# A change to a kernel

A Trainium2 kernel in raw Bass. Each change is traced through the code before it is run; then its result is given, and at the end why.

## The inputs

From the reference program:

~~~python
D_MODEL = 1024
BATCH = 1
SEQ = 256
DEPTH = 2
GRID_W = 64
HEAD_DIM = 128
ATTN_WIDTH = D_MODEL
N_HEADS = ATTN_WIDTH // HEAD_DIM
N_KV_HEADS = 2
GROUP = N_HEADS // N_KV_HEADS
KV_WIDTH = N_KV_HEADS * HEAD_DIM
Q_BLOCK = 128
ROPE_THETA = 10000.0
ROPE_HALF = HEAD_DIM // 2
POOL_WINDOWS = (2, 4, 8, 16)
N_POOL_GROUPS = 4
POOL_WIDTH = D_MODEL // 2
POOL_GROUP_DIM = POOL_WIDTH // N_POOL_GROUPS
IN_COLS = ATTN_WIDTH + 2 * KV_WIDTH + POOL_WIDTH + 2 * D_MODEL
N_PEER_HEADS = 8
PEER_QUERY_DIM = 512
SUBKEY_DIM = PEER_QUERY_DIM // 2
N_KEYS = 128
N_EXPERTS = N_KEYS * N_KEYS
PEER_TOPK = 16
TOKEN_BLOCK = 128
N_ADA = 6
EPS = 1e-6
CTX_LEN = 256
N_HEADS_2 = 16
HEAD_DIM_2 = D_MODEL // N_HEADS_2
D_FF = 2816
N_MIXERS = 2
NA_KH_MAX = 8
NA_KW = 16
NA_QC = 16
NA_KBW = 2 * NA_KW
CONV_W = 3
ROPE_BASE = 10000.0
N_MOD = 9
N_NA_LAYERS = (DEPTH + N_MIXERS - 1) // N_MIXERS
N_CONV_LAYERS = DEPTH // N_MIXERS
DN_ALPHA = (2.0 * DEPTH) ** 0.25
LN_EPS = 1e-6
def setup_inputs(seed=0):
    out = dict(first_inputs(seed))
    for name, value in second_inputs(seed + 1).items():
        if name != "x":
            out[name + "_2"] = value
    return out
def setup_inputs(seed=0):
    import zlib
    import numpy as np
    out = dict(_drawn_inputs(seed))
    spreads = {}
    factors = {'ada_b': 3.935,
     'norm_mix_w': 3.745,
     'q_norm_w': 8.0,
     'k_norm_w': 8.0,
     'pool_scale': 4.09,
     'norm_ffn_w': 2.795,
     'ctx_2': 200.0,
     'ada_b_2': 4.44,
     'na_rpb_2': 64.0,
     'c_ctx_2': 8.0}
    for name, (base, spread) in spreads.items():
        noise = np.random.default_rng([zlib.crc32(name.encode()), seed]).standard_normal(out[name].shape)
        drawn = base * np.exp(spread * noise) if base else spread * noise
        out[name] = jnp.asarray(drawn.astype(out[name].dtype))
    for name, factor in factors.items():
        out[name] = (out[name] * factor).astype(out[name].dtype)
    return out
~~~

## The kernel

This version passes the check below. Parts that the changes do not touch are left out, as marked.

~~~python
from collections import namedtuple
import numpy as np
import concourse.bass as bass
from concourse import mybir
from concourse.alu_op_type import AluOpType as ALU
F32 = mybir.dt.float32
F32R = mybir.dt.float32r
U32 = mybir.dt.uint32
ACT = mybir.ActivationFunctionType
AX = mybir.AxisListType
P = 128
D = 1024
KT = D // P
T = 256
TT = T // P
DEPTH = 2
GRID_W = 64
EPS = 1e-6
HEADS, KV_HEADS, HEAD_DIM = 8, 2, 128
# ... lines 20 to 23 left out
PEER_HEADS, TOPK, KEYS = 8, 16, 128
# ... lines 25 to 27 left out
FF_TILES = 22
ROWS = T // GRID_W
NA_KW = 16
# ... lines 31 to 35 left out
BATCH = 4
TURN_AT, GATES_FROM = 57, 60
EXP_AT = (26, 53)
# ... lines 39 to 44 stand in the diff
    def put(stage, units, name, columns):
        assert len(units) == len(columns), (stage, len(units), len(columns))
        for k, column in zip(units, columns):
            out[stage, k] = (name, column)
    def rows_of(js):
        return [4 + 3 * j for j in js]
    def beside_layer(l, name, columns):
        put(f"w_in.{l}", (2, 3, 4, 6, 7, 8, 10, 11, 12, 14, 16, 18, 20, 23, 25, 30), name, columns[0:16])
        put(f"pool_o.{l}", range(1, POOL_GROUPS), name, columns[16:19])
        put(f"attn_o.{l}", (2,), name, columns[19:20])
        put(f"w_out.{l}", (1, 3, 5, 6), name, columns[20:24])
# ... lines 56 to 66 stand in the diff
    put("kv_ctx", (0, 1, 2, 3, 5, 7, 9), "fold2", two[69:76])
    put("qkv", (0, 1, 2, 3, 5, 7, 9, 11, 15, 17, 19, 21), "fold2", two[76:88])
    put("ffn.0.1", rows_of(range(21)), "fold2", two[88:109])
    put("ffn.1.0", rows_of(range(21)), "fold2", two[109:130])
    put("conv_in", range(1, 13, 2), "fold2", two[130:136])
# ... lines 72 to 117 left out
    for name, units, split, source, groups in rows:
# ... lines 119 to 127 left out
    folded = [unit for unit in order if unit[0].startswith("fold")]
    place = {unit: q for q, unit in enumerate(order)}
    out, s, r, g = {}, 0, 0, 0
    for name, units, split, source, groups in rows:
        before = ROW_UNITS if name.startswith("w_in") else 0
# ... lines 133 to 137 left out
    spans = dict(zip(starts, zip(starts.values(), ends)))
# ... lines 139 to 161 left out
    at, out = 0, {}
# ... lines 163 to 169 left out
    at, out = 0, {}
# ... lines 171 to 174 left out
class Steps:
    def __init__(self):
        self.n = 0
    def one(self):
# ... lines 179 to 182 left out
        self.at = {}
    def __call__(self, name, k=1):
        self.at[name] = self.at.get(name, 0) + k
        return self.at[name]
def build(nc, ctx, stream, columns, tables, x_in, ctx_in, rpb, c_rows, norm_rows, head_rows, h_spill, c_spill, gate_spill, out):
    stages, order, place, spans, folded_units, fold_at, _ = plan()
    fold_after = folds_after()
# ... lines 190 to 192 left out
    def sb(name, shape, dt=F32):
        return ctx.enter_context(nc.sbuf_tensor(name, shape, dt))
# ... lines 195 to 200 stand in the diff
    wh = sb("wh", [P, 4, HALF], F32R)
    wl = sb("wl", [P, 4, HALF], F32R)
    side_at = -(-nc.sbuf_base // 32) * 32
    side = sb("side", [P, 3072])
    AP_ = side[:, 0:2 * T].rearrange("p (n w) -> p n w", w=T)
    AG = side[:, 2 * T:4 * T].rearrange("p (n w) -> p n w", w=T)
    HV = side[:, 2 * T:6 * T].rearrange("p (n w) -> p n w", w=T)
# ... lines 208 to 215 stand in the diff
    c_query = side[:, 0:D].rearrange("p (n w) -> p n w", w=D // 2)
    c_ffn = side[:, :].rearrange("p (n w) -> p n w", w=6 * T)[:, :, 4 * T:6 * T]
    arena_at = -(-nc.sbuf_base // 32) * 32
    arena = sb("arena", [P, T * KEYS])
    def in_arena(name, shape, at, dt):
        return nc.alloc_sbuf_tensor_at(name, shape, dt, offset=arena_at + 4 * at)
# ... lines 222 to 226 left out
    mod1 = sb("mod1", [P, DEPTH, 48])
    mod2 = sb("mod2", [P, 72 * DEPTH + 40])
    def second_mod(l, a, b, side=0):
        at = 72 * DEPTH if side else 72 * l
        return mod2[:, at + a:at + b]
    scale = sb("scale", [P, KT])
# ... lines 233 to 239 stand in the diff
    CHUNKS = [(tt, half) for half in range(2) for tt in range(TT)]
    def tokens_of(c):
        tt, half = CHUNKS[c]
        return XT[:, tt, HALF * half:HALF * (half + 1)]
# ... lines 244 to 250 stand in the diff
        return arena[:, at:at + n * w].rearrange("p (n w) -> p n w", w=w)
    def spread(view, n):
        return view.unsqueeze(1).broadcast_to([P, n, view.shape[-1]])
    def column(name, k=0, n=1):
        at = col_at[name][0]
        return cols[:, at + k:at + k + n]
    gates = arena[:, :].rearrange("p (t j) -> p t j", j=KEYS)
    PROJ, SQ, QW, ROT, ROPED, RMS = 0, 8192, 10752, 13312, 15872, 18432
# ... lines 259 to 272 left out
    QT, KTL, KTC, TMP, VNAT = 16384, 18432, 22528, 26624, 28672
# ... lines 274 to 288 left out
    TOKEN_HEADS = QK_HEADS * HEAD_DIM
    HEAD_WEIGHTS = PROJ + TT * TOKEN_HEADS
    COS_Q, SIN_Q, COS_K, SIN_K = (POOLX + T * n for n in range(4))
    SQUARE_SUMS, HEAD_ROOTS, HEAD_INVERSES = RMS, RMS + 32, RMS + 64
    def heads_of(at, tt, keys=False):
        first = at + tt * TOKEN_HEADS
# ... lines 295 to 299 left out
    cos2_q, sin2_q = A(TAB2 + 2 * T, T), A(TAB2 + 3 * T, T)
    swap2 = A(TAB2 + 4 * T, P)
# ... lines 302 to 309 stand in the diff
    def turned_tile(n, o):
        return banks[((0, 2, 1, 3), (0, 2, 1, 3), (0, 1, 6, 7), (0, 2, 1, 3))[n][o // 2]][:, (o % 2) * T:(o % 2 + 1) * T]
    def gate_row(half):
        return arena[:, GATE_ROW + HALF * half:GATE_ROW + HALF * (half + 1)]
    def norm_row(n, which, half):
        at = NORM_ROWS[n] + D * which + HALF * half
        return arena[:, at:at + HALF]
    raw_ready = [sem(f"raw_ready{i}") for i in range(4)]
    hi_ready = sem("hi_ready")
    lo_ready = sem("lo_ready")
    halves_free = sem("halves_free")
# ... lines 321 to 328 left out
    c_loaded = sem("c_loaded")
    rows_loaded = sem("rows_loaded")
# ... lines 331 to 336 stand in the diff
    folded = sem("folded")
    mod_ready = sem("mod_ready")
# ... lines 339 to 375 left out
    choices_turned = sem("choices_turned")
    choices_copied = sem("choices_copied")
# ... lines 378 to 383 stand in the diff
    ctx_staged = [sem(f"ctx_staged{i}") for i in range(2)]
    row_high = sem("row_high")
    row_ready = sem("row_ready")
    onehots_free = sem("onehots_free")
    gate_banks_free = sem("gate_banks_free")
# ... lines 389 to 421 left out
    out_ready = sem("out_ready")
    OPENED = 2
# ... lines 424 to 429 stand in the diff
    def batches_of(u):
        return [b for b in range(BATCHES) if GATES_FROM + b == u]
    CTX_FROM = 103
# ... lines 433 to 437 left out
    def sum_closed(engine, st, half):
        engine.wait_ge(halves_free, SLOTS + 2 * (st.s + st.units - 1) + half + 1)
    @block.sync
    def _(sp):
        seen = Seen()
        def released(q):
            name, k = order[q]
            if name in fold_at:
                return folded, folds_by(name, k)
            st = stages[name]
            return (lo_ready, 2 * (st.s + k) + 2) if st.split else (raw_used, st.r + k + 1)
        def load(q):
            name, k = order[q]
            source = fold_at[name] if name in fold_at else stages[name].source
            if q >= 4:
                sp.wait_ge(*released(q - 4))
            sp.dma_start(raw[:, q % 4, :], stream[source + k, :, :]).then_inc(raw_ready[q % 4], 16)
        sp.dma_start(c_kept[:, :, :], c_rows[0, :, :].rearrange("p (n w) -> p n w", w=D // 2)).then_inc(c_loaded, 16)
        for q in range(FIRST_FOLDS + 2):
            load(q)
        def load_h(l, j):
            sp.dma_start(HV[:, j % 4, :], h_spill[j, :, :]).then_inc(h_loaded[j % 4], 16)
# ... lines 460 to 492 stand in the diff
                if q >= 4:
                    sp.wait_ge(*released(q - 4))
                sp.dma_start(raw[:, q % 4, :], stream[st.source + k, :, :]).then_inc(raw_ready[q % 4], 16)
            rounds = (st.units - 4) // 4
            if rounds > 0:
                per = 8 if st.split else 4
                with sp.Fori(0, rounds) as i:
                    for b in range(4):
                        q = st.q + 4 + b
                        s, v = released(q - 4)
                        sp.wait_ge(s, v + per * i)
                        sp.dma_start(raw[:, q % 4:q % 4 + 1, :],
                                     stream[bass.ds(st.source + 4 + b + 4 * i, 1), :, :]
                                     .rearrange("a p n -> p a n")).then_inc(raw_ready[q % 4], 16)
            for k in range(4 + 4 * max(rounds, 0), st.units):
                q = st.q + k
                sp.wait_ge(*released(q - 4))
                sp.dma_start(raw[:, q % 4, :], stream[st.source + k, :, :]).then_inc(raw_ready[q % 4], 16)
        for c, (tt, half) in enumerate(CHUNKS):
            sp.wait_ge(out_ready, c + 1)
            sp.dma_start(out[:, tt, HALF * half:HALF * (half + 1)], tokens_of(c)).then_inc(stored, 16)
        sp.wait_ge(stored, 16 * len(CHUNKS))
    @block.gpsimd
    def _(pool):
# ... lines 517 to 520 left out
        pool.memset(mean_d[:, :], 1.0 / D).then_inc(constants_set, 1)
# ... lines 522 to 524 left out
        pool.wait_ge(folded, FIRST_FOLDS)
        for n in range(2):
            pool.dma_start(c_rows_at[:, n * D:(n + 1) * D], c_rows[1 + n, :, :]).then_inc(rows_loaded, 16)
        for l in range(DEPTH):
            if l:
# ... lines 530 to 537 stand in the diff
            pool.dma_start(A(HEAD_WEIGHTS, 2 * HEAD_DIM), head_rows[l, :, :]).then_inc(head_rows_loaded, 16)
            if l == 0:
# ... lines 540 to 554 stand in the diff
            if k >= 2:
# ... lines 556 to 558 left out
        pool.wait_ge(gate_done, KEYS * DEPTH)
        pool.dma_start(c_ffn, c_spill[0, :, :].rearrange("p (n w) -> p n w", w=D // 2)).then_inc(ffn_c_loaded, 16)
        pool.wait_ge(space_free, DEPTH)
        pool.dma_start(tiles(CTX, KT), ctx_in).then_inc(tables_loaded, 16)
# ... lines 563 to 570 left out
        pool.tensor_scalar(tiles(CTX, KT), tiles(CTX, KT), ALPHA, None, ALU.mult).then_inc(view_ready, 1)
# ... lines 572 to 609 left out
    def _(act):
# ... lines 611 to 613 left out
        def hi(st, k, i=0, per=0):
            s, q = st.s + k, place[st.name, k]
            for half in range(2):
                if half == 0:
                    act.wait_ge(raw_ready[q % 4], 16 * (q // 4 + 1) + 4 * per * i)
                n = 2 * s + half
# ... lines 620 to 625 stand in the diff
            b = st.units if b is None else b
            def take(k, i, per):
                if evacuate is not None:
                    group_done(st, k, i, per)
                    bank = banks[OPENED + k] if opened and k < 2 else banks[4 + (st.g + k) % 2]
                    evacuate(k + per * i, bank, 2 + st.g + k + 1 + per * i)
            def step(k, i, per):
                hi(st, k + 1, i, per)
                take(k, i, per)
# ... lines 635 to 639 left out
            count = b - a - (b == st.units)
# ... lines 641 to 658 left out
        def to_arena(at, func=ACT.Copy, scale=1.0):
# ... lines 660 to 663 left out
        def pairs(st, nin, func, hooks=None, then=None, opened=False):
# ... lines 665 to 719 left out
        def operand(ks, source, shift=None, pair=first_pair):
# ... lines 721 to 736 left out
        def token_root(bank, func, dst, updates=0):
# ... lines 738 to 741 left out
        def copy_sum(st):
            for half in range(2):
                sum_closed(act, st, half)
                act.activation(token_sums[:, 0, HALF * half:HALF * (half + 1)], banks[half][:, :],
                               ACT.Copy).then_inc(sum_copied[0], 1)
        act.wait_ge(c_loaded, 16)
        act.activation(c_kept[:, :, :], c_kept[:, :, :], ACT.Silu).then_inc(c_ready, 1)
# ... lines 749 to 753 left out
        for l in range(DEPTH):
            take_table(ACT.Sqrt)
            squares(X, SQ, *((x_done, "x_done") if l else (None, None)))
            root(banks[6][:, 0:T], rms)
# ... lines 758 to 763 stand in the diff
            product(st, None, 2, 8)
            def square_heads(tt, bank, at, n):
                act.activation(A(SQ + tt * TOKEN_HEADS + at, n), bank[:, 0:n], ACT.Square).then_inc(head_squares, 1)
            def root_heads(n, at, width):
                act.wait_ge(head_sums, 6 * l + n)
                act.activation(A(HEAD_ROOTS + at, width), A(SQUARE_SUMS + at, width), ACT.Sqrt, bias=eps[:, 0:1],
                               scale=1.0 / HEAD_DIM).then_inc(head_rms, 1)
            def normed_heads(tt, heads):
                for h in heads:
                    source = banks[6 + tt][:, (h - HEADS) * P:(h - HEADS + 1) * P] if h >= HEADS else \
                        banks[2 * tt + h // 4][:, (h % 4) * P:(h % 4 + 1) * P]
                    act.activation(A(PROJ + tt * TOKEN_HEADS + h * P, P), source, ACT.Copy,
                                   scale=head_column(HEAD_INVERSES, tt, h)).then_inc(heads_normed, 1)
# ... lines 777 to 819 left out
            def exps(h):
# ... lines 821 to 823 left out
                for qb in range(TT):
                    if hh >= 2:
                        act.wait_ge(transposed, hh - 1)
                    act.activation(A(PR + (h % 2) * 512 + qb * T, T), banks[HEAD_BANKS[h % 4]][:, qb * T:(qb + 1) * T],
                                   ACT.Exp, bias=small[:, o + 2 + qb:o + 3 + qb], scale=softmax_scale,
                                   accum_out=small[:, o + 4 + qb:o + 5 + qb]).then_inc(exp_done, 1)
# ... lines 830 to 850 left out
            def square_tile(k, bank, released):
                act.wait_ge(group_free, released)
# ... lines 853 to 859 left out
            U, V = stages[f"expert_u.{l}"], stages[f"expert_v.{l}"]
            for c in range(4):
                if c == 3:
                    hi(U, 0)
                for tt in range(TT):
                    if tt == 0:
                        act.wait_ge(route_scores, seen("route_scores"))
                    else:
# ... lines 868 to 881 stand in the diff
                    row_highs(0)
# ... lines 883 to 918 stand in the diff
            if l == 0:
                copy_sum(V)
            hi(stages["ffn.0.0" if l else "w_in.1"], 1)
        ctx_tiles, modul, rms = tiles(CTX, KT), tiles(TMP, KT), A(RMS2, T)
# ... lines 923 to 929 left out
        def order_gate(n):
            act.wait_ge(gate_loaded, 32 * (n + 1))
            act.activation(A(GATE_ROW, D).rearrange("p (k w) -> p k w", w=P),
                           A(GATE_SPREAD, D).rearrange("p (w k) -> p k w", k=KT), ACT.Copy).then_inc(gate_ready, 1)
        def token_statistics(n):
            for c in range(len(CHUNKS)):
                act.wait_ge(local_mean, len(CHUNKS) * n + c + 1)
                act.activation(A(SQUARED + HALF * c, HALF), tokens_of(c), ACT.Square, bias=stat(LOCAL + c),
                               accum_out=stat(SPREAD + c)).then_inc(spread_ready, 1)
            act.wait_ge(variance_ready, n + 1)
            act.activation(stat(DEVIATION, TT), stat(VARIANCE, TT), ACT.Sqrt, bias=eps[:, 0:1],
                           scale=1.0 / D).then_inc(deviation_ready, 1)
        def boundary(n):
            token_statistics(n)
            act.wait_ge(inverse_ready, n + 1)
            part = XT[:, 0, T:D]
# ... lines 946 to 979 left out
        st = stages["kv_ctx"]
# ... lines 981 to 993 left out
        product(st, None, 15, 16, then=stages["qkv"])
        values(st, 2)
        st = stages["qkv"]
        product(st, to_arena(QT), 0, 16)
        product(st, None, 16, 24, then=stages["na_o"])
        values(st, 0)
        before = DEPTH * HEADS
# ... lines 1001 to 1039 left out
        st = stages["conv_o"]
# ... lines 1041 to 1053 left out
    def _(dve):
        seen = Seen()
        steps = Steps()
        tt_op = dve.tensor_tensor
        MUL, ADD, SUB = ALU.mult, ALU.add, ALU.subtract
        def step(ins):
            ins.then_inc(dve_step, steps.one())
        def settle():
            dve.wait_ge(dve_step, steps.n)
        def lo(st, k, i=0, per=0):
            s, q = st.s + k, place[st.name, k]
            for half in range(2):
                n = 2 * s + half
# ... lines 1067 to 1093 stand in the diff
            b = st.units if b is None else b
            def take(k, i, per):
                if evacuate is not None:
                    group_done(st, k, i, per)
                    bank = banks[OPENED + k] if opened and k < 2 else banks[4 + (st.g + k) % 2]
                    evacuate(k + per * i, bank)
            def one(k, i, per):
# ... lines 1101 to 1107 left out
            count = b - a - (b == st.units)
# ... lines 1109 to 1119 left out
        def summed(at):
            def evacuate(k, bank):
                dve.wait_ge(parts_copied, seen("parts_copied"))
                part = arena[:, bass.ds(at + k * T, T)]
# ... lines 1124 to 1130 left out
        def pairs(st, nin, combine, hooks=None, then=None, opened=False):
# ... lines 1132 to 1198 left out
        def rest(ks, source, shift=None, pair=first_pair):
# ... lines 1200 to 1224 left out
        def scale_plus_one(dst, src, weight=None):
            step(dve.tensor_scalar(dst, src, 1.0, None, ADD))
            settle()
            if weight is not None:
                step(tt_op(dst, dst, weight, MUL))
                settle()
        def add_bias(l, which, a, b, sides=1):
            last = (f"fold1.{l}", b - 1) if which == 1 else ("fold2", 72 * l + b - 1)
            dve.wait_ge(folded, folds_by(*last))
            if which == 1:
                step(tt_op(mod1[:, l, a:b], mod1[:, l, a:b], column(f"ada_b.{l}", a, b - a), ADD))
            else:
                for side in range(sides):
                    view = second_mod(l, a, b, side)
                    step(tt_op(view, view, column(f"ada_b_2.{l}", a, b - a), ADD))
            settle()
# ... lines 1241 to 1255 left out
        def operand_coefficients(l, base, side, weight, bias=None):
# ... lines 1257 to 1267 left out
        def context_factors():
            operand_coefficients(0, 0, 1, None)
        X_ = X[:, :, :]
        for l in range(DEPTH):
# ... lines 1272 to 1460 left out
            def gate_attention(k, bank):
                tt_op(A(ATTNO + k * T, T), bank[:, 0:T], A(PROJ + (16 + k) * T, T), MUL).then_inc(group_free, 1)
# ... lines 1463 to 1465 left out
                tt_op(modul[:, k, :], A(ATTNO + k * T, T), A(PROJ + (24 + k) * T, T), ADD).then_inc(m_ready, 1)
# ... lines 1467 to 1472 left out
            scale_plus_one(scale[:, :], mod1[:, l, 32:40], column(f"norm_ffn.{l}", 0, KT))
            invert(A(RMS, T))
            operand(X_, modul, factor, shift2, A(RMS, T))
            product(stages[f"query.{l}"], summed(QUERY), opened=True)
# ... lines 1477 to 1485 stand in the diff
                scores = tiles(SCORES + tt * LISTS * KEYS, LISTS, KEYS)
                repl = tiles(REPL, LISTS, KEYS)
                vals, idxf = tiles(VALS, LISTS, TOPK), tiles(IDXF, LISTS, TOPK)
# ... lines 1489 to 1596 left out
            while fed[0] <= TURN_AT + 2:
                feed()
            for tt in range(TT):
                tokens = slice(tt * P, (tt + 1) * P)
# ... lines 1601 to 1606 stand in the diff
            def batch(view):
# ... lines 1608 to 1639 stand in the diff
            row_lows(0)
            gated(1)
# ... lines 1642 to 1658 stand in the diff
                    staged = HS[:, k % 2, :]
                    dve.tensor_scalar(staged, staged, coef[:, 0, k:k + 1], coef[:, 1, k:k + 1], MUL, ADD)\
                       .then_inc(m_ready, 1)
                k = ctx_tile_at(j, 2) if l else None
                if k is not None:
                    dve.wait_ge(xh_ready, seen("xh_ready"))
                    tt_op(XL[:, k, :], HS[:, k % 2, :], XH[:, k, :].bitcast(F32), SUB).then_inc(xl_ready, 1)
# ... lines 1666 to 1686 left out
        def centre(view, tile_wise=True):
# ... lines 1688 to 1746 left out
        st = stages["kv_ctx"]
# ... lines 1748 to 1763 left out
        st = stages["qkv"]
# ... lines 1765 to 1783 left out
        before = DEPTH * HEADS
# ... lines 1785 to 1827 left out
            def gated(c):
                tt, half = CHUNKS[c]
                if tt == 0:
                    dve.wait_ge(first_tokens, 2 * n + half + 1)
                else:
                    sum_closed(dve, st, half)
                step(tt_op(A(GATED + HALF * c, HALF), banks[2 * tt + half][:, :], gate_row(half), MUL))
                at["gated", c] = steps.n
# ... lines 1836 to 1923 left out
        def ffn(name, l, which, n, then, after=None):
# ... lines 1925 to 1943 left out
        st = stages["conv_in"]
        cu, conv = tiles(CU, KT, T + 2), tiles(CT, KT)
        b_gate, c_gate, hv = tiles(CONV, KT), tiles(CONV + 8 * T, KT), tiles(CONV + 16 * T, KT)
        product(st, None, 0, 4, opened=True)
# ... lines 1948 to 2004 left out
        begun = [weighted_out(0)]
# ... lines 2006 to 2014 left out
    def _(pe):
# ... lines 2016 to 2073 left out
        def product(st, a=0, b=None, pair=first_pair, opened=False, merged=False):
# ... lines 2075 to 2113 left out
        def token_rows(st, k, i, per, j, first, final, by_tokens=False):
# ... lines 2115 to 2161 left out
        def pairs(st, nin, hooks=None, pair=first_pair, before_acc=None, opened=False):
# ... lines 2163 to 2231 left out
        for l in range(DEPTH):
# ... lines 2233 to 2324 left out
            pe.wait_ge(group_free, 2 + stages[f"query.{l}"].g + 32)
            for c in range(4):
                q = st.q + c
                pe.wait_ge(raw_ready[q % 4], 16 * (q // 4 + 1))
# ... lines 2329 to 2338 left out
            U, V = stages[f"expert_u.{l}"], stages[f"expert_v.{l}"]
            first = l * BATCHES
            def spread_choices(b):
# ... lines 2342 to 2351 stand in the diff
                tile(U, u, 0, 0, banks[4 + (U.g + u) % 2][:, 0:T], first_pair)
# ... lines 2353 to 2363 left out
            pe.wait_ge(gate_banks_free, 2 + BATCHES * (l + 1))
            def row(j, i=0, start=False, final=False):
                pe.wait_ge(row_ready, KEYS * l + j + 1 + 2 * i)
# ... lines 2367 to 2385 left out
        st = stages["kv_ctx"]
# ... lines 2387 to 2397 left out
        st = stages["qkv"]
# ... lines 2399 to 2415 left out
        before = DEPTH * HEADS
# ... lines 2417 to 2518 left out
    at, n = table_places()
    out = np.zeros((P, n), np.float32)
    def put(name, value):
        a, w = at[name]
        out[:, a:a + w] = value
# ... lines 2524 to 2557 left out
    first = np.clip(qc - NA_KW // 2, 0, GRID_W - NA_KW)
# ... lines 2559 to 2568 left out
    stream = np.empty((placed, P, UNIT), np.float32)
    def put(name, units):
        at = stages[name].source
        stream[at:at + len(units)] = units
# ... lines 2573 to 2601 left out
    at = stages["qkv"].source + 2 * KT
# ... lines 2603 to 2608 left out
    at, n = column_places()
    out = np.empty((P, n), np.float32)
    def put(name, v):
        a, w = at[name]
        out[:, a:a + w] = np.asarray(v).reshape(w, P).T
# ... lines 2614 to 2636 left out
def kernel(**inputs):
# ... lines 2638 to 2649 left out
    nc = bacc.Bacc("TRN2", target_bir_lowering=False, num_devices=1)
# ... lines 2651 to 2657 stand in the diff
    r = run_bass_kernel_spmd(nc, [arrays], core_ids=[0])
    y = r.results[0]["out_t"]
    return np.ascontiguousarray(y.transpose(1, 0, 2).reshape(T, D))[None]
~~~

## The check

Each version is built for the chip and then run in the instruction-level simulator with its race detector on. The run must end, and the outputs must be finite and agree with the reference within bounds. A version can fail by a data race, a semaphore race, a deadlock, NaN or inf, wrong values, a read of memory that it has not written, or a refusal by the build. The simulator fills memory that was never written with NaN and refuses most reads of bytes that still belong to an earlier tile. The race detector takes semaphore waits and drains, with what follows from them, as order. Queue order serves between TensorE's matmuls and transposes, except in the row-tile case below; on another engine it does not order a compute instruction's write after an earlier compute instruction's read, whatever the distance. It also counts as data races, when nothing orders them, two engines on one PSUM bank and 32-partition quadrant, reads included; two matmuls from different row tiles of one tiling mode into one bank and quadrant; and two Pool instructions in which different Q7 cores both read or both write the same 16 partitions, the cores being counted from each operand's start partition. A wait on an engine's compute instruction covers its earlier compute instructions. Most reads of SBUF or PSUM bytes last written under another tensor's name are refused, padding included.

## Change 1, to the kernel above

~~~diff
--- before.py
+++ after.py
@@ -39,6 +39,11 @@
 POOL_MIX_AFTER = 28
 UNIT = 1024
 HALF = UNIT // 2
+EARLY_COLUMNS = 7
+FOLDED_BESIDE_VALUES = (range(4, 119, 5), range(4, 88, 6))
+MIXED_FOLDS = [("fold2", n // 3) if n % 3 == 2 else ("fold1.1", n - n // 3) for n in range(21)] + \
+              [("fold1.1", 14), ("fold1.1", 15)]
+COEFFICIENTS_AT = (120, 92)
 Stage = namedtuple("Stage", "name units split source q s r g")
 def folds_after():
     out = {}
@@ -56,11 +61,13 @@
         put(f"query.{l}", range(3, 32, 4), name, columns[24:32])
     one = list(range(6 * KT))
     beside_layer(0, "fold1.0", one[16:48])
-    put("expert_u.0", range(66, 114, 3), "fold1.1", one[0:16])
     beside_layer(1, "fold1.1", one[16:48])
     two = list(range(DEPTH * 72))
     put("query.1", (5, 9, 13, 17, 21, 25, 29, 30), "fold2", two[40:48])
-    put("expert_u.1", range(64, 106, 2), "fold2", two[0:21])
+    place_of = dict(zip(FOLDED_BESIDE_VALUES[0], MIXED_FOLDS))
+    for k, (name, column) in place_of.items():
+        put("expert_v.0", (k,), name, [column])
+    put("expert_v.1", FOLDED_BESIDE_VALUES[1], "fold2", two[EARLY_COLUMNS:21])
     put("ffn.0.0", rows_of((2, 3, 4) + tuple(range(10, 21))), "fold2", two[21:35])
     put("ffn.0.0.x", rows_of(range(21)), "fold2", two[35:40] + two[48:64])
     put("ffn.0.0.x", [3 + 3 * j for j in (1, 2, 3, 4, 7)], "fold2", two[64:69])
@@ -195,6 +202,7 @@
     def sem(name):
         return ctx.enter_context(nc.semaphore(name))
     X = sb("X", [P, KT, T])
+    xhl_at = -(-nc.sbuf_base // 32) * 32
     XHL = sb("XHL", [P, KT, 2, T], F32R)
     XH, XL = XHL[:, :, 0, :], XHL[:, :, 1, :]
     raw = sb("raw", [P, 4, UNIT])
@@ -208,8 +216,7 @@
     AH = nc.alloc_sbuf_tensor_at("AH", [P, 2, T], F32R, offset=side_at + 4 * 6 * T)
     AL = nc.alloc_sbuf_tensor_at("AL", [P, 2, T], F32R, offset=side_at + 4 * 8 * T)
     HOT = BATCH * P
-    hot_j = side[:, 0:2 * HOT].rearrange("p (n w) -> p n w", w=HOT)
-    by_weight = side[:, 2 * HOT:4 * HOT].rearrange("p (n w) -> p n w", w=HOT)
+    hot_i = nc.alloc_sbuf_tensor_at("hot_i", [P, 2, HOT], F32R, offset=side_at)
     unweighted = side[:, 4 * HOT:5 * HOT]
     HS = side[:, 5 * HOT:5 * HOT + 2 * T].rearrange("p (n w) -> p n w", w=T)
     c_rows_at = side[:, 0:2 * D]
@@ -233,7 +240,13 @@
     coef = sb("coef", [P, 2, KT])
     view_coef = sb("view_coef", [P, 2, KT])
     routed = sb("routed", [P, 3, T])
+    c_kept_at = -(-nc.sbuf_base // 32) * 32
     c_kept = sb("c_kept", [P, 2, D // 2])
+    by_weight = [nc.alloc_sbuf_tensor_at(f"by_weight{n}", [P, BATCH, 2, P], F32R, offset=at)
+                 for n, at in enumerate((side_at + 4 * 2 * HOT, c_kept_at))]
+    c_experts, c_context, unread_experts = (
+        nc.alloc_sbuf_tensor_at(name, [P, 2, D // 2], F32, offset=xhl_at + 4 * 2 * T * k)
+        for name, k in (("c_experts", 6), ("c_context", 4), ("unread_experts", 2)))
     small = sb("small", [P, 64])
     UNREAD = 62
     XT = X[:, :, :].rearrange("p k t -> p (k t)").rearrange("p (n w) -> p n w", w=D)
@@ -244,7 +257,12 @@
     def stat(at, n=1):
         return small[:, at:at + n]
     TOTAL, LOCAL, SPREAD, APART, BETWEEN, MEAN, VARIANCE, DEVIATION, INVERSE, OFFSET = (0, 4, 8, 12, 14, 16, 18, 20, 22, 24)
-    banks = [ctx.enter_context(nc.psum_tensor(f"bank{i}", [P, 512], F32)) for i in range(8)]
+    bank = ctx.enter_context(nc.psum_tensor("bank", [P, 8, 512], F32))
+    banks = [bank[:, i, :] for i in range(8)]
+    weight_parts = (arena[:, T * KEYS - T:T * KEYS], routed[:, 2, :])
+    def gate_halves(b):
+        first = 2 * (b % 2)
+        return bank[:, first:first + 2, :].rearrange("p b (t n w) -> p (b t) n w", n=2, w=P)
     def A(at, n):
         return arena[:, at:at + n]
     def tiles(at, n, w=T):
@@ -302,8 +320,7 @@
     mask = A(TAB2 + 4 * T + P, GRID_W)
     TURN_BANKS = (0, 1, 2, 3, 6)
     SUMS = 30720
-    c_experts = tiles(SUMS + D, 2, D // 2)
-    unread_experts, unread_ffn = tiles(SUMS, 2, D // 2), tiles(QT, 2, D // 2)
+    unread_ffn = tiles(QT, 2, D // 2)
     token_sums = tiles(SUMS, TT, D)
     def turned_sum(o):
         return banks[(0, 2, 1, 3)[o // 2]][:, (o % 2) * T:(o % 2 + 1) * T]
@@ -331,6 +348,7 @@
     c_stored = sem("c_stored")
     query_c_loaded = sem("query_c_loaded")
     experts_c_loaded = sem("experts_c_loaded")
+    kept_c_loaded = sem("kept_c_loaded")
     context_c_loaded = sem("context_c_loaded")
     ffn_c_loaded = sem("ffn_c_loaded")
     c_ready = sem("c_ready")
@@ -378,6 +396,8 @@
     onehots_ready = sem("onehots_ready")
     unweighted_ready = sem("unweighted_ready")
     weighted_ready = sem("weighted_ready")
+    lows_weighted = sem("lows_weighted")
+    lows_copied = sem("lows_copied")
     h_stored = [sem(f"h_stored{i}") for i in range(2)]
     h_loaded = [sem(f"h_loaded{i}") for i in range(4)]
     gate_done = sem("gate_done")
@@ -424,6 +444,11 @@
     PAIR_BANKS, SWAP_BANKS = (4, 0), (0, 1, 2, 3, 6, 7, 6, 7)
     SLOTS = 4
     BATCHES = T // BATCH
+    WHOLE_UNITS = range(GATES_FROM + 2, GATES_FROM + BATCHES)
+    def weighed_by_vector(b):
+        return [(n, 1) for n in range(BATCH - 2 - b % 2, BATCH)]
+    def weighed_by_scalar(b):
+        return [(n, 0) for n in range(BATCH)] + [(n, 1) for n in range(BATCH - 2 - b % 2)]
     block = ctx.enter_context(nc.Block())
     def folds_by(name, k):
         return folded_units.index((name, k)) + 1
@@ -460,33 +485,25 @@
         def load_values(l):
             st = stages[f"expert_v.{l}"]
             sp.wait_ge(onehots_free, 2 + BATCHES * (l + 1))
-            for j in range(8):
+            at, end = spans[st.name]
+            for j in range(KEYS):
                 if j >= 4:
                     sp.wait_ge(gate_done, KEYS * l + j - 3)
                 sp.wait_ge(h_stored[j % 2], 16 * (KEYS // 2 * l + j // 2 + 1))
                 load_h(l, j)
-                load(st.q + j)
-            for n in range(2):
-                sp.wait_ge(h_stored[n], 16 * KEYS // 2 * (l + 1))
-            with sp.Fori(0, KEYS // 4 - 2) as i:
-                for b in range(4):
-                    sp.wait_ge(gate_done, KEYS * l + 8 + b - 3 + 4 * i)
-                    sp.dma_start(HV[:, b:b + 1, :], h_spill[bass.ds(8 + b + 4 * i, 1), :, :]
-                                 .rearrange("a p n -> p a n")).then_inc(h_loaded[b], 16)
-                    q = st.q + 8 + b
-                    s, v = released(q - 4)
-                    sp.wait_ge(s, v + 8 * i)
-                    sp.dma_start(raw[:, q % 4:q % 4 + 1, :], stream[bass.ds(st.source + 8 + b + 4 * i, 1), :, :]
-                                 .rearrange("a p n -> p a n")).then_inc(raw_ready[q % 4], 16)
+                upto = place[st.name, j + 1] if j + 1 < KEYS else end
+                for q in range(at, upto):
+                    load(q)
+                at = upto
         for st in stages.values():
             if st.name.startswith("pool_mix"):
+                continue
+            if st.name.startswith("expert_v"):
+                load_values(int(st.name[-1]))
                 continue
             if st.name in mixed_stages:
                 for q in range(*spans[st.name]):
                     load(q)
-                continue
-            if st.name.startswith("expert_v"):
-                load_values(int(st.name[-1]))
                 continue
             for k in range(4 if st.units >= 4 else st.units):
                 q = st.q + k
@@ -530,8 +547,6 @@
                 pool.wait_ge(xl_ready, made["w_in.1"])
                 pool.dma_start(c_query, c_spill[0, :, :].rearrange("p (n w) -> p n w", w=D // 2))\
                     .then_inc(query_c_loaded, 16)
-                pool.dma_start(c_experts, c_spill[0, :, :].rearrange("p (n w) -> p n w", w=D // 2))\
-                    .then_inc(experts_c_loaded, 16)
                 pool.wait_ge(space_free, l)
             pool.dma_start(A(TAB1, 2 * T + POOL_GROUPS * T),
                            tables[:, at1:at1 + 2 * T + POOL_GROUPS * T]).then_inc(tables_loaded, 16)
@@ -540,15 +555,20 @@
                 pool.wait_ge(c_ready, 2)
                 for n in range(2):
                     pool.dma_start(c_spill[n, :, :], c_rows_at[:, n * D:(n + 1) * D]).then_inc(c_stored, 16)
-                pool.wait_ge(c_stored, 32)
-            else:
-                pool.wait_ge(folded, folds_by("fold1.1", 47))
-                pool.dma_start(c_kept[:, :, :], c_spill[1, :, :].rearrange("p (n w) -> p n w", w=D // 2))\
-                    .then_inc(context_c_loaded, 16)
+                pool.dma_start(c_spill[2, :, :].rearrange("p (n w) -> p n w", w=D // 2), c_kept[:, :, :])\
+                    .then_inc(c_stored, 16)
+                pool.wait_ge(c_stored, 48)
             U = stages[f"expert_u.{l}"]
             for u in range(KEYS):
                 pool.wait_ge(group_free, 2 + U.g + u + 1)
                 pool.dma_start(h_spill[u, :, :], HS[:, u % 2, :]).then_inc(h_stored[u % 2], 16)
+            pool.wait_ge(onehots_free, 2 + BATCHES * (l + 1))
+            pool.dma_start(c_kept[:, :, :], c_spill[1 if l else 2, :, :].rearrange("p (n w) -> p n w", w=D // 2))\
+                .then_inc(context_c_loaded if l else kept_c_loaded, 16)
+            pool.wait_ge(halves_free, SLOTS + 2 * (U.s + KEYS))
+            for n, view in enumerate((c_experts, c_context)):
+                pool.dma_start(view[:, :, :], c_spill[n, :, :].rearrange("p (n w) -> p n w", w=D // 2))\
+                    .then_inc(experts_c_loaded, 16)
         for n in range(2):
             pool.wait_ge(h_stored[n], 16 * KEYS // 2 * DEPTH)
         for k in range(KT):
@@ -620,6 +640,12 @@
                 act.wait_ge(halves_free, n + 1 + 2 * per * i)
                 act.activation(wh[:, n % 4, :], raw[:, q % 4, HALF * half:HALF * (half + 1)],
                                ACT.Copy).then_inc(hi_ready, 1)
+        def hi_whole(st, k):
+            n, q = 2 * (st.s + k), place[st.name, k]
+            act.wait_ge(raw_ready[q % 4], 16 * (q // 4 + 1))
+            act.wait_ge(halves_free, n + 2)
+            act.activation(wh[:, n % 4:n % 4 + 2, :].rearrange("p n w -> p (n w)"), raw[:, q % 4, :],
+                           ACT.Copy).then_inc(hi_ready, 2)
         def group_done(st, k, i=0, per=0):
             act.wait_ge(halves_free, SLOTS + 2 * (st.s + k + 1) + 2 * per * i)
         def product(st, evacuate=None, a=0, b=None, then=None, opened=False, both=False):
@@ -758,6 +784,8 @@
             if l == 0:
                 hi(stages["w_in.0"], 0)
                 hi(stages["w_in.0"], 1)
+            else:
+                act.wait_ge(folded, folds_by(*MIXED_FOLDS[-1]))
             operand(range(KT), modul, lambda k: mod1[:, l, k:k + 1])
             st = stages[f"w_in.{l}"]
             hi(st, 2)
@@ -868,14 +896,16 @@
                         act.wait_ge(raw_used, stages[f"sub_keys.{l}"].r + c + 1)
                     act.activation(A(SCORES + tt * LISTS * KEYS + c * 512, 512), banks[6 + tt][:, :],
                                    ACT.Copy).then_inc(route_evacuated, 1)
-            def row_highs(j, i=0):
-                act.wait_ge(gate_done, KEYS * l + j + 1 + 4 * i)
+            def row_highs(j):
+                act.wait_ge(gate_done, KEYS * l + j + 1)
                 if j >= 2:
-                    act.wait_ge(halves_free, SLOTS + 2 * (V.s + j - 2 + 1) + 8 * i)
+                    act.wait_ge(halves_free, SLOTS + 2 * (V.s + j - 2 + 1))
                 act.activation(AH[:, j % 2, :], AP_[:, j % 2, :], ACT.Copy).then_inc(row_high, 1)
             first = l * BATCHES
             for u in range(KEYS):
-                if u + 1 < KEYS:
+                if u + 1 in WHOLE_UNITS:
+                    hi_whole(U, u + 1)
+                elif u + 1 < KEYS:
                     hi(U, u + 1)
                 else:
                     hi(V, 0)
@@ -883,36 +913,32 @@
                 for b in batches_of(u):
                     act.wait_ge(unweighted_ready, first + b + 1)
                     act.wait_ge(onehots_free, first + b + 1)
-                    for n in range(BATCH):
+                    for n, part in weighed_by_scalar(b):
                         t = BATCH * b + n
-                        last = act.activation(by_weight[:, b % 2, n * P:(n + 1) * P], unweighted[:, n * P:(n + 1) * P],
-                                              ACT.Copy, scale=routed[:, 2, t:t + 1])
+                        last = act.activation(by_weight[b % 2][:, n, part, :], unweighted[:, n * P:(n + 1) * P], ACT.Copy,
+                                              scale=weight_parts[part][:, t:t + 1])
                     last.then_inc(weighted_ready, 1)
+                for b in batches_of(u - 2):
+                    act.wait_ge(onehots_free, 2 + first + b + 1)
+                    act.activation(A(b * HOT, HOT).rearrange("p (t w) -> p t w", w=P), gate_halves(b)[:, :, 1, :],
+                                   ACT.Copy).then_inc(lows_copied, 1)
                 group_done(U, u)
                 if l or u >= 2:
                     act.wait_ge(h_stored[u % 2], 16 * (KEYS // 2 * l + u // 2))
                 act.activation(HS[:, u % 2, :], banks[4 + (U.g + u) % 2][:, 0:T], ACT.Gelu).then_inc(group_free, 1)
-                for b in batches_of(u - 2):
-                    act.wait_ge(onehots_free, 2 + first + b + 1)
-                    if l and HOT * b >= SUMS:
-                        act.wait_ge(folded, folds_by("fold2", 20))
-                    act.activation(A(b * HOT, HOT), banks[b % 2][:, :], ACT.Copy).then_inc(gate_banks_free, 1)
                 if u in EXP_AT:
                     act.wait_ge(top_shifted, seen("top_shifted"))
                     w = A(CHOICES + 384 * EXP_AT.index(u) + 256, P)
                     act.activation(w, w, ACT.Exp).then_inc(top_exp, 1)
             hi(V, 1)
             row_highs(1)
-            unrolled = CTX_FROM - 1 if l else KEYS - 2
-            with act.Fori(0, unrolled // 4) as i:
-                for j in range(2, 6):
-                    hi(V, j, i, 4)
-                    row_highs(j, i)
-            for j in range(2 + unrolled // 4 * 4, KEYS):
+            for j in range(2, KEYS):
                 hi(V, j)
                 row_highs(j)
                 k = ctx_tile_at(j, 1) if l else None
                 if k is not None:
+                    if k == 0:
+                        act.wait_ge(folded, folds_by("fold2", 20))
                     act.wait_ge(m_ready, seen("m_ready"))
                     act.activation(XH[:, k, :], HS[:, k % 2, :], ACT.Copy).then_inc(xh_ready, 1)
             hi(stages["ffn.0.0" if l else "w_in.1"], 0)
@@ -1067,27 +1093,40 @@
                 dve.wait_ge(hi_ready, n + 1 + 2 * per * i)
                 tt_op(wl[:, n % 4, :], raw[:, q % 4, HALF * half:HALF * (half + 1)], wh[:, n % 4, :].bitcast(F32),
                       SUB).then_inc(lo_ready, 1)
-            if (st.name, k) in fold_after:
+            if (st.name, k) in fold_after and not st.name.startswith("expert_v"):
                 fold(st.name, *fold_after[st.name, k])
+        def fold_context(host, n):
+            q = place["fold2", n]
+            dve.wait_ge(experts_c_loaded, 32 * (int(host[-1]) + 1))
+            dve.wait_ge(raw_ready[q % 4], 16 * (q // 4 + 1))
+            unit = raw[:, q % 4, :].rearrange("p (n w) -> p n w", w=D // 2)
+            dve.scalar_tensor_tensor(unread_experts[:, :, :], unit, 1.0, c_context[:, :, :], MUL, MUL, accum_out=second_mod(0, n, n + 1, 1))
         def fold(host, name, n):
             q = place[name, n]
             if name == "fold2":
                 l, at = divmod(n, 72)
                 dst = second_mod(l, at, at + 1)
-                c, loaded, unread = ((c_query, query_c_loaded, None) if host == "query.1" else
-                                     (c_experts, experts_c_loaded, unread_experts) if host == "expert_u.1" else
-                                     (c_ffn, ffn_c_loaded, unread_ffn))
-                dve.wait_ge(loaded, 16)
+                c, loaded, count = ((c_query, query_c_loaded, 16) if host == "query.1" else
+                                    (c_experts[:, :, :], experts_c_loaded, 32 * (int(host[-1]) + 1)) if host.startswith("expert_v") else
+                                    (c_ffn, ffn_c_loaded, 16))
+                dve.wait_ge(loaded, count)
             else:
                 c, dst = c_kept[:, :, :], mod1[:, int(name[-1]), n:n + 1]
                 dve.wait_ge(c_ready, 1)
+                if host.startswith("expert_v"):
+                    dve.wait_ge(kept_c_loaded, 16)
             dve.wait_ge(raw_ready[q % 4], 16 * (q // 4 + 1))
             unit = raw[:, q % 4, :].rearrange("p (n w) -> p n w", w=D // 2)
-            if name == "fold2" and n < 40:
+            if name == "fold2" and n < 40 and not host.startswith("expert_v"):
                 dve.wait_ge(context_c_loaded, 16)
-                dve.scalar_tensor_tensor(unread, unit, 1.0, c_kept[:, :, :], MUL, MUL,
+                dve.scalar_tensor_tensor(unread_ffn, unit, 1.0, c_kept[:, :, :], MUL, MUL,
                                          accum_out=second_mod(0, n, n + 1, 1))
             dve.scalar_tensor_tensor(unit, unit, 1.0, c, MUL, MUL, accum_out=dst).then_inc(folded, 1)
+        def lo_whole(st, k):
+            n, q = 2 * (st.s + k), place[st.name, k]
+            dve.wait_ge(hi_ready, n + 2)
+            high, low = (view[:, n % 4:n % 4 + 2, :].rearrange("p n w -> p (n w)") for view in (wh, wl))
+            tt_op(low, raw[:, q % 4, :], high.bitcast(F32), SUB).then_inc(lo_ready, 2)
         def group_done(st, k, i=0, per=0):
             dve.wait_ge(halves_free, SLOTS + 2 * (st.s + k + 1) + 2 * per * i)
         def product(st, evacuate=None, a=0, b=None, then=None, opened=False):
@@ -1477,9 +1516,12 @@
             U, V = stages[f"expert_u.{l}"], stages[f"expert_v.{l}"]
             lo(U, 0)
             fed = [1]
-            dve.wait_ge(c_stored, 32)
+            dve.wait_ge(c_stored, 48)
             def feed():
-                lo(U, fed[0])
+                if fed[0] in WHOLE_UNITS:
+                    lo_whole(U, fed[0])
+                else:
+                    lo(U, fed[0])
                 fed[0] += 1
             for tt in range(TT):
                 RI, RJ, RW = (CHOICES + 384 * tt + P * n for n in range(3))
@@ -1601,6 +1643,11 @@
                 dve.wait_ge(choices_turned, seen("choices_turned"))
                 step(dve.tensor_copy(routed[:, :, tokens], banks[tt][:, 0:3 * P].rearrange("p (n w) -> p n w", w=P)))
             settle()
+            high, low = weight_parts
+            step(dve.tensor_copy(high.bitcast(F32R), low))
+            settle()
+            step(tt_op(low, low, high, SUB))
+            settle()
             assert fed[0] == GATES_FROM
             def over_tokens(n, b):
                 return routed[:, n, BATCH * b:BATCH * (b + 1)].unsqueeze(2).broadcast_to([P, BATCH, P])
@@ -1608,32 +1655,42 @@
                 return view.rearrange("p (t w) -> p t w", w=P)
             first = l * BATCHES
             keys = spread(iota[:, :], BATCH)
+            def close_gates(b):
+                dve.wait_ge(lows_copied, first + b + 1)
+                part = batch(A(b * HOT, HOT))
+                tt_op(part, gate_halves(b)[:, :, 0, :], part, ADD).then_inc(gate_banks_free, 1)
             for b in range(BATCHES):
                 while fed[0] <= GATES_FROM + b:
                     feed()
                 if b or l:
                     dve.wait_ge(weighted_ready, first + b)
-                tt_op(batch(unweighted), keys, over_tokens(0, b), ALU.is_equal).then_inc(unweighted_ready, 1)
+                    dve.wait_ge(lows_weighted, first + b)
+                tt_op(batch(unweighted), keys, over_tokens(1, b), ALU.is_equal).then_inc(unweighted_ready, 1)
                 dve.wait_ge(onehots_free, first + b + 1)
-                tt_op(batch(hot_j[:, b % 2, :]), keys, over_tokens(1, b), ALU.is_equal).then_inc(onehots_ready, 1)
+                tt_op(batch(hot_i[:, b % 2, :]), keys, over_tokens(0, b), ALU.is_equal).then_inc(onehots_ready, 1)
+                dve.wait_ge(unweighted_ready, first + b + 1)
+                for n, part in weighed_by_vector(b):
+                    t = BATCH * b + n
+                    last = dve.tensor_scalar(by_weight[b % 2][:, n, part, :], unweighted[:, n * P:(n + 1) * P],
+                                             weight_parts[part][:, t:t + 1], None, MUL)
+                last.then_inc(lows_weighted, 1)
+                if b >= 3:
+                    close_gates(b - 3)
+            for b in range(BATCHES, BATCHES + 3):
+                feed()
+                close_gates(b - 3)
             while fed[0] < KEYS:
                 feed()
-            def gated(j, i=0, more=0):
-                dve.wait_ge(h_loaded[j % 4], 16 * (KEYS // 4 * l + j // 4 + 1) + 16 * i)
+            def gated(j):
+                dve.wait_ge(h_loaded[j % 4], 16 * (KEYS // 4 * l + j // 4 + 1))
                 tt_op(AP_[:, j % 2, :].unsqueeze(2), HV[:, j % 4, :].unsqueeze(2),
-                      gates[:, :, bass.ds(j + more, 1)], MUL).then_inc(gate_done, 1)
-            def row_lows(j, i=0):
-                dve.wait_ge(row_high, KEYS * l + j + 1 + 4 * i)
+                      gates[:, :, bass.ds(j, 1)], MUL).then_inc(gate_done, 1)
+            def row_lows(j):
+                dve.wait_ge(row_high, KEYS * l + j + 1)
                 if j >= 2:
-                    dve.wait_ge(halves_free, SLOTS + 2 * (V.s + j - 2 + 1) + 8 * i)
+                    dve.wait_ge(halves_free, SLOTS + 2 * (V.s + j - 2 + 1))
                 tt_op(AL[:, j % 2, :], AP_[:, j % 2, :], AH[:, j % 2, :].bitcast(F32), SUB).then_inc(row_ready, 1)
             add_bias(l, 1, 40, 48)
-            if l == 0:
-                add_bias(1, 1, 0, 16)
-                scale_plus_one(scale[:, :], mod1[:, 1, 8:16], column("norm_mix.1", 0, KT))
-            else:
-                add_bias(0, 2, 0, 16, sides=2)
-                context_factors()
             dve.wait_ge(gate_banks_free, 2 + BATCHES * (l + 1))
             gated(0)
             lo(V, 0)
@@ -1642,17 +1699,29 @@
             lo(V, 1)
             row_lows(1)
             gated(2)
-            unrolled = CTX_FROM - 1 if l else KEYS - 2
-            with dve.Fori(0, unrolled // 4) as i:
-                for j in range(2, 6):
-                    lo(V, j, i, 4)
-                    row_lows(j, i)
-                    gated(j + 1, i, 4 * i)
-            for j in range(2 + unrolled // 4 * 4, KEYS):
+            begun = None
+            for j in range(2, KEYS):
                 lo(V, j)
                 row_lows(j)
                 if j + 1 < KEYS:
                     gated(j + 1)
+                if begun is not None:
+                    fold(V.name, *begun)
+                    begun = None
+                if (V.name, j) in fold_after:
+                    name, n = fold_after[V.name, j]
+                    if name == "fold2":
+                        fold_context(V.name, n)
+                        begun = (name, n)
+                    else:
+                        fold(V.name, name, n)
+                if j == COEFFICIENTS_AT[l]:
+                    if l == 0:
+                        add_bias(1, 1, 0, 16)
+                        scale_plus_one(scale[:, :], mod1[:, 1, 8:16], column("norm_mix.1", 0, KT))
+                    else:
+                        add_bias(0, 2, 0, 16, sides=2)
+                        context_factors()
                 k = ctx_tile_at(j, 0) if l else None
                 if k is not None:
                     dve.wait_ge(ctx_staged[k % 2], 16 * (k // 2 + 1))
@@ -2342,10 +2411,11 @@
                 pe.wait_ge(gate_banks_free, first + b + 1)
                 pe.wait_ge(onehots_ready, first + b + 1)
                 pe.wait_ge(weighted_ready, first + b + 1)
+                pe.wait_ge(lows_weighted, first + b + 1)
                 for n in range(BATCH):
-                    at = slice(n * P, (n + 1) * P)
-                    last = pe.matmul(banks[b % 2][:, at], by_weight[:, b % 2, at], hot_j[:, b % 2, at], start=True,
-                                     stop=True)
+                    out = banks[2 * (b % 2) + n // 2][:, (n % 2) * T:(n % 2 + 1) * T]
+                    last = pe.matmul(out.rearrange("p (n w) -> p n w", n=2), hot_i[:, b % 2, n * P:(n + 1) * P],
+                                     by_weight[b % 2][:, n, :, :], start=True, stop=True)
                 last.then_inc(onehots_free, 1)
             for u in range(KEYS):
                 pe.wait_ge(group_free, U.g + u + 1)
@@ -2651,7 +2721,7 @@
     args = [nc.dram_tensor(name, a.shape, F32, kind="ExternalInput").ap() for name, a in arrays.items()]
     out = nc.dram_tensor("out_t", (P, TT, D), F32, kind="ExternalOutput").ap()
     h_spill = nc.dram_tensor("h_spill", (KEYS, P, T), F32, kind="Internal").ap()
-    c_spill = nc.dram_tensor("c_spill", (2, P, D), F32, kind="Internal").ap()
+    c_spill = nc.dram_tensor("c_spill", (3, P, D), F32, kind="Internal").ap()
     gate_spill = nc.dram_tensor("gate_spill", (len(BOUNDARIES), D), F32, kind="Internal").ap()
     with ExitStack() as ctx:
         build(nc, ctx, *args, h_spill, c_spill, gate_spill, out)
~~~

### Trace

1. Hunks in order.
 - Constants and `folds_after`: folds leave `expert_u.*` for `expert_v.0` (23 units) and `expert_v.1` (14 units).
 - Aliases: `hot_i` and `by_weight[0]` on `side`, `by_weight[1]` on `c_kept`; `c_experts`, `c_context`, `unread_experts` on XHL.
 - PSUM becomes one tensor `bank`; `weight_parts` puts high weights in arena 32512..32767 and lows in `routed[:, 2]`.
 - Semaphores `kept_c_loaded`, `lows_weighted`, `lows_copied`; the sharing lists of `weighed_by_*`.
 - Sync: `load_values` unrolled. Pool: third spill row, `c_kept` reload, two loads into XHL.
 - ACT: `hi_whole`, weighing, low copies before `group_done`, unrolled V loop.
 - DVE: `fold_context`, `lo_whole`, weight split, `close_gates`, coefficients moved to j = 120 and 92.
 - PE: four 256-column F32R matmuls per batch.

2. Fold counts. `range(4,119,5)` gives 4..114, 23 units. `MIXED_FOLDS` has 21+2 entries: n = 2,5,..,20 give fold2 0..6, and the other n give n - n//3 = 0,1,2,3,..,13, then 14 and 15. That is 16 columns of fold1.1 and 7 of fold2. `range(4,88,6)` gives 4..82, 14 units, against `two[7:21]`, 14. Every column appears once.

3. Side layout in floats. `hot_i` takes 0..1023, `by_weight[0]` 4*2*128 = 1024 floats from 1024 to 2047, `unweighted` 2048..2559, HS 2560..3071. `by_weight[1]` is 1024 floats, the size of `c_kept`. `c_experts` starts at 6*512 of XHL's 4096 and ends at 4096; `c_context` takes k = 4,5 and `unread_experts` k = 2,3. No overlap.

4. Gate product. Stationary is `hot_i` from `over_tokens(0, b)`, moving is the one-hot of index 1 times the weight, so rows are i and columns j, as before. Token n goes to bank 2*(b%2)+n//2, columns (n%2)*256, high first and low second. `gate_halves` reads `(t n w)` with t=2, n=2, w=128: same places. Steps 512 and 256 merge as `(b t)`. Each matmul has start and stop; a second start in the bank clears bits and leaves data, as the Trainium skill's PSUM page states. Both operands are written under F32R names. High is rounded by the F32R copy and low is the remainder, so their sum keeps the weight closely.

5. Does the high-weight strip collide with gates? Batch b writes A(512b, 512). Batch 62 ends at 32255; batch 63 covers 32256..32767 and overwrites the strip. The strip's last readers are ACT's batch 63 products. ACT's copy waits `onehots_free` for 2+first+64, and PE waited `weighted_ready` for that batch, so the reads are complete. DVE's weighing reads only part 1, in `routed`. Closed.

6. Buffer turns. Batch b waits `onehots_free >= first+b+1`; with the opening 2 this means batch b-2 is consumed. Before rewriting `unweighted`, DVE waits both `weighted_ready` and its own `lows_weighted` at first+b. DVE's weighing waits its own `unweighted_ready`. For b even DVE takes lows 2,3 and ACT 0,1; for odd 1,2,3 and 0. All eight products exist, and PE waits both counts.

7. Banks. Batch b uses 0,1 or 2,3. ACT reads lows, DVE waits `lows_copied` at first+b+1 and only then reads highs, so no shared bank. The next use, b+2, has PE waiting `gate_banks_free` first+b+3, which is close of b. At b=0 and 1, earlier readers of banks 0 to 3 on ACT or DVE precede `weighted_ready` and `onehots_ready`, which PE waits for. V's matmuls wait 2+64(l+1), the last close.

8. Can the earlier ACT wait lock up? At u=70 ACT weighs batch 10, then copies lows of batch 8. DVE's iteration 11 feeds unit 71, whose hi ACT issued at u=70, and closes batch 8. PE's batch 10 needs batch 8 closed; ACT reaches that copy before `group_done(U, 70)`. The line placing `spread_choices` on PE is left out. If it runs at b+60, b+61 or b+62 after the tile, the needed items are all earlier: tile u needs only `lo` u, fed at the head of iteration u-60, and evacuation of u-2. No cycle is found. After the loop fed is 124; three feeds and closes 61..63 follow, then 127.

9. Whole units 62..123. n = 2(s+k) is even, so n%4 is 0 or 2 and the slice fits in four. The wait `halves_free >= n+2` equals 4+(n-2), so halves n-4 and n-3 are consumed. Increments of 2 keep the counts.

10. `c_kept` life. ACT and DVE write `by_weight[1]` only after DVE's `c_stored` 48, so the spill has been read out; the query folds precede `unweighted_ready`. Pool reloads it after all batches of `onehots_free`, row 2 in layer 0 and row 1 in layer 1. fold1.1 beside V waits `kept_c_loaded` 16; context folds in ffn wait `context_c_loaded` 16. Both read bytes last written under `c_kept`.

11. XHL life. The loads wait `halves_free` for all U units, so PE has finished reading it; V uses AH and AL. In layer 0, ACT's next operand waits for ("fold1.1",15) at j=114, later than fold2 6 (j=104, completed at 105). In layer 1 the last fold is begun at 82 and ended at 83; ACT's first XH write waits fold2 20. DVE's XL writes follow `xh_ready`. `experts_c_loaded` counts 32 then 64, the second pair issued only after U.1, far beyond the first wait.

12. Is the in-place fold after `fold_context` a write after a read without a wait? `fold_context` reads `unit` and one iteration later `fold` writes it on DVE, with no wait covering the first found between them. The version before, which passes, issues the same two instructions back to back on `unit`, reading and then rewriting the same elements, so this pattern is not what the detector objects to there. The distance does not worsen it; some doubt remains.

13. `load_values`. For j=4 in layer 0, sync loads h 4, unit 4, fold; for j=5, unit 5. The delayed fold2 at j=9 runs at DVE's j=10 after `gated(11)`, which needs h 11, issued after unit 10. The first load needing that fold's slot is four places later, unit 13. `load_h(11)` needs gate_done 8. No wait is circular. `h_stored` has one store in flight per parity, since ACT waits before rewriting HS.

14. Coefficients. At j=120 fold1.1 0..15 are done (last at 114). At j=92 fold2 0..15 and their context twins are done, the wait on `folded` covering them. The first context tile comes from j=103.

15. Weighing. Layout, counts and alias lifetimes close. The riskiest access is the XHL alias read by `fold_context`, closed by the waits on `halves_free` before and on `folded` after. Residual risk lies in step 12's pattern and the left-out plan lines. The forecast is a clean run.

Verdict before the run: it passes the check (chance of passing: 80 in 100).

### Result

The version passed the check. It also gave the right result on a Trainium2 chip.

## Why change 1 passed

A near version failed with a data race:

~~~text
RaceCondition: Single-core race (core 0)
WRITE(side) without proper synchronization with prior op READ(side) which is DVE instruction #895, but this WRITE is only synchronized with DVE instructions through #893.
Prior Instruction I-15222 : DVE TensorScalarPtr wait:S[unweighted_ready]>=1 out=[dt.float32r@by_weight0_52_set+640:[[1024, 128], [1, 128]]] in=[dt.float32@side_set+2304:[[3072, 128], [1, 128]], dt.float32@routed_set+514:[[768, 128], [1, 1]]] op0=AluOpType.mult reverse0=False op1=AluOpType.bypass reverse1=False apply_transpose=False is_tensor_scalar_addr=False is_scalar_tensor_tensor=False is_tensor_tensor_scan=False negate_second_output=False 
[cut]
~~~

From that version to this one (the hunks that bear on the fault; 8 others are left out):

~~~diff
--- before.py
+++ after.py
@@ -1642,18 +1665,19 @@
                 if b or l:
                     dve.wait_ge(weighted_ready, first + b)
+                    dve.wait_ge(lows_weighted, first + b)
                 tt_op(batch(unweighted), keys, over_tokens(1, b), ALU.is_equal).then_inc(unweighted_ready, 1)
                 dve.wait_ge(onehots_free, first + b + 1)
                 tt_op(batch(hot_i[:, b % 2, :]), keys, over_tokens(0, b), ALU.is_equal).then_inc(onehots_ready, 1)
                 dve.wait_ge(unweighted_ready, first + b + 1)
-                for n, part in WEIGHED_BY_VECTOR:
+                for n, part in weighed_by_vector(b):
                     t = BATCH * b + n
                     last = dve.tensor_scalar(by_weight[b % 2][:, n, part, :], unweighted[:, n * P:(n + 1) * P],
                                              weight_parts[part][:, t:t + 1], None, MUL)
                 last.then_inc(lows_weighted, 1)
-                if b >= 2:
-                    close_gates(b - 2)
-            for b in range(BATCHES, BATCHES + 2):
+                if b >= 3:
+                    close_gates(b - 3)
+            for b in range(BATCHES, BATCHES + 3):
                 feed()
-                close_gates(b - 2)
+                close_gates(b - 3)
             while fed[0] < KEYS:
                 feed()
~~~

The weak spot is the single `unweighted` buffer, read by two engines and rewritten every batch. ACT's reads are covered by `dve.wait_ge(weighted_ready, first + b)`. DVE's own reads, the `tensor_scalar` instructions of `weighed_by_vector`, are covered by `dve.wait_ge(lows_weighted, first + b)`. `last.then_inc(lows_weighted, 1)` stands on the last of them, and the checker's stated rule lets a wait on an engine's compute instruction cover its earlier compute instructions.

The near version lacked that second wait. Its message names the prior read: I-15222, DVE #895, with `side_set+2304`, which is 2048 + 256, token slot 2 of `unweighted`. The output `by_weight0_52_set+640` is 2*256 + 128, the low part of slot 2, and `routed_set+514` is token 2, so this is batch 0. The message is cut before naming the unordered write to `side`, but the code gives it: the next write of these bytes is batch 1's `is_equal` into `unweighted`. It was synchronized only through #893, which is two instructions before the read and so fits batch 0's fill of `unweighted`. That is as far as `weighted_ready` reaches, since ACT itself waits for `unweighted_ready`.

The rule comes from the check's description and the message: outside TensorE, queue order does not order a compute instruction's write after an earlier compute instruction's read. With the wait, batch 1 needs `lows_weighted` at 1. Layer 0's batch 0 has no earlier low products to wait for. The present version passed both the simulator and the chip; the near version on a chip is not run.

The trace in hindsight. The forecast was right, and step 6 decided it, naming both counts that guard `unweighted`. Step 13 is false: "The delayed fold2 at j=9 runs at DVE's j=10 after `gated(11)`". The fold after j=9 is `("fold1.1", 1)`, folded at once. The first fold2 in layer 0 is at 4 + 5*2 = 14 and is folded at j=15 after `gated(16)`. Its slot is needed by unit 18, not "unit 13". The order still closes: `load_h` of 16 needs `gate_done` 13. Step 12 left a doubt about the in-place fold after `fold_context`; the checker accepted it. Step 8 rested partly on a guess at where PE calls `spread_choices`, whose lines are left out; the clean run settles the deadlock doubt.

To carry over. When one engine both fills a single-buffered scratch tile and takes over some of its reads, check that a wait or an explicit drain orders its next fill after its own last read, as well as a wait after the other engine's reads.
